# A change to a kernel

A Trainium2 kernel in Tile for eight cores. Each change is traced through the code before it is run; then its result is given, and at the end why.

## The inputs

From the reference program:

~~~python
D_MODEL = 1024
BATCH = 1
SEQ = 1024
DEPTH = 1
N_MIXERS = 2
N_META = 16
FOX_HEADS = 16
FOX_HEAD_DIM = D_MODEL // FOX_HEADS
FOX_Q_BLOCK = 128
HGRN_EXPAND = 128
HGRN_HEADS = D_MODEL // HGRN_EXPAND
HGRN_DK = HGRN_EXPAND
HGRN_DV = D_MODEL // HGRN_HEADS
HGRN_CHUNK = 64
FFN_HIDDEN = -(-8 * D_MODEL // (3 * 256)) * 256
N_FOX = (DEPTH + N_MIXERS - 1) // N_MIXERS
N_HGRN = DEPTH // N_MIXERS
EPS = 1e-6
kernel_name = "fox_hgrn2_interleaved_meta_trunk"
_drawn_inputs = setup_float32
def setup_float32(seed: int = 0) -> dict:
    key = jax.random.key(0)
    ks = jax.random.split(key, 18)
    D = D_MODEL
    nrm = lambda k, shape, fan: jax.random.normal(k, shape, jnp.float32) * fan ** -0.5
    gain = lambda k, shape: 1.0 + 0.02 * jax.random.normal(k, shape, jnp.float32)
    return {
        "x": jax.random.normal(ks[0], (BATCH, SEQ, D), jnp.float32),
        "meta_tokens": jax.random.normal(ks[1], (N_META, D), jnp.float32),
        "attn_norm": gain(ks[2], (DEPTH, D)),
        "ffn_norm": gain(ks[3], (DEPTH, D)),
        "final_norm": gain(ks[4], (D,)),
        "fox_w_in": nrm(ks[5], (N_FOX, D, 4 * D + FOX_HEADS), D),
        "fox_b_f": jax.random.uniform(ks[6], (N_FOX, FOX_HEADS), jnp.float32, 1.0, 4.0),
        "fox_q_norm": gain(ks[7], (N_FOX, FOX_HEAD_DIM)),
        "fox_k_norm": gain(ks[8], (N_FOX, FOX_HEAD_DIM)),
        "fox_w_out": nrm(ks[9], (N_FOX, D, D), D),
        "hgrn_w_in": nrm(ks[10], (N_HGRN, D, 4 * D), D),
        "hgrn_lower_bounds": 0.1 * jax.random.normal(ks[11], (DEPTH, D), jnp.float32),
        "hgrn_g_norm": gain(ks[12], (N_HGRN, HGRN_DV)),
        "hgrn_w_out": nrm(ks[13], (N_HGRN, D, D), D),
        "ffn_w_in": nrm(ks[14], (DEPTH, D, 2 * FFN_HIDDEN), D),
        "ffn_w_out": nrm(ks[15], (DEPTH, FFN_HIDDEN, D), FFN_HIDDEN),
    }
def setup_float32(seed=0):
    import zlib
    import numpy as np
    out = dict(_drawn_inputs(seed))
    spreads = {}
    factors = {'meta_tokens': 3.561,
     'attn_norm': 8.0,
     'ffn_norm': 4.117,
     'final_norm': 2.873,
     'fox_q_norm': 8.0,
     'fox_k_norm': 8.0}
    for name, (base, spread) in spreads.items():
        noise = np.random.default_rng([zlib.crc32(name.encode()), seed]).standard_normal(out[name].shape)
        drawn = base * np.exp(spread * noise) if base else spread * noise
        out[name] = __import__('jax').numpy.asarray(drawn.astype(out[name].dtype))
    for name, factor in factors.items():
        out[name] = (out[name] * factor).astype(out[name].dtype)
    return out
def setup_inputs():
    return {k: jnp.asarray(v).astype(jnp.bfloat16) for k, v in setup_float32(0).items()}
~~~

## The kernel

This version passes the check below. Lines that stand in the diff are not repeated here, as marked.

~~~python
import concourse.bass as bass
import concourse.tile as tile
from concourse import mybir
from concourse.kernels.custom_comms.operand import DstId, remote_transfer
from concourse.libnrt import PhysicalAddress, get_dma_mask_from_physical, logical_to_physical_core_id
BF, F16, F32 = mybir.dt.bfloat16, mybir.dt.float16, mybir.dt.float32
ACT = mybir.ActivationFunctionType
ALU = mybir.AluOpType
AX = mybir.AxisListType
D = 1024
KT = 8
NT = 8
HID = 2816
HB = 22
# ... lines 15 to 20 stand in the diff
    nc = tc.nc
    pid = nc.sync.partition_id()
    x = ins["x"][0]
    meta = ins["meta_tokens"]
    w_in = ins["fox_w_in"][0]
    out = outs[0][0]
    cpool = tc.sbuf_pool(name="const", bufs=1)
    work = tc.sbuf_pool(name="work", bufs=2)
    pp = tc.psum_pool(name="psum", bufs=1)
# ... lines 30 to 62 stand in the diff
        wfi, wfo, wo = {}, [], []
        def load_wfi(b):
            if b < 20:
                for a, o in enumerate((0, HID)):
                    t = cp.tile([128, KT, 512], BF, name="w8", tag="w8", bufs=16)
                    nc.sync.dma_start(out=t[:], in_=wfi_src[:, :, o + b * 128:o + b * 128 + 512])
                    for j in range(4):
                        wfi[a, b + j] = (t, j * 128)
                return
            t = cp.tile([128, KT, 512], BF, name="w8", tag="w8", bufs=16)
            for a, o in enumerate((0, HID)):
                nc.sync.dma_start(out=t[:, :, a * 256:(a + 1) * 256], in_=wfi_src[:, :, o + 20 * 128:o + 22 * 128])
                for j in range(2):
                    wfi[a, 20 + j] = (t, a * 256 + j * 128)
        def load_rows(src, lst, b, e):
# ... lines 78 to 87 stand in the diff
        xown = cp.tile([128, D], BF, name="xown")
        nc.sync.dma_start(out=xown[:], in_=x[bass.ds(pid * 128, 128), :])
        gffn = cp.tile([128, D], BF, name="gffn")
        nc.sync.dma_start(out=gffn[:], in_=ins["ffn_norm"][0:1, :].broadcast_to([128, D]))
        for b in range(4, HB, 4):
            load_wfi(b)
        gfin = cp.tile([128, D], BF, name="gfin")
# ... lines 95 to 105 stand in the diff
        nc.gpsimd.memset(neg_f[:], -1.0 / CS)
        upper = cp.tile([128, 128], F32, name="upper")
        nc.gpsimd.affine_select(out=upper[:], in_=neg_f[:], pattern=[[1, 128]], compare_op=ALU.is_ge,
                                fill=0.0, base=0, channel_multiplier=-1)
        zero_f = cp.tile([128, 128], F32, name="zero_f")
        nc.gpsimd.memset(zero_f[:], 0.0)
        mqk = cp.tile([128, 128], BF, name="mqk")
        nc.gpsimd.affine_select(out=mqk[:], in_=zero_f[:], pattern=[[-1, 128]], compare_op=ALU.is_ge,
                                fill=-1e30, base=0, channel_multiplier=1)
        mkq = cp.tile([128, 128], BF, name="mkq")
        nc.gpsimd.affine_select(out=mkq[:], in_=zero_f[:], pattern=[[1, 128]], compare_op=ALU.is_ge,
# ... lines 117 to 127 stand in the diff
        logf = cp.tile([128, 2, 9], F32, name="logf")
        pre = cp.tile([128, 2, 10], F32, name="pre")
        nc.vector.memset(pre[:, :, 0], 0.0)
        cneg = cp.tile([128, 2, 9], F32, name="cneg")
        vaug = cp.tile([128, 9, 130], BF, name="vaug")
        nc.vector.memset(vaug[:, :, 64:65], 1.0)
        qk = cp.tile([128, 9, 4, 72], F16, name="qk")
        nc.gpsimd.memset(qk[:, :, 0:2, 64:66], 0.0)
        nc.gpsimd.memset(qk[:, :, 0:2, 66:69], CS)
        nc.gpsimd.memset(qk[:, :, 2:4, 64:66], CS)
        kgain = cp.tile([128, 1], F32, name="kgain")
        nc.gpsimd.memset(kgain[:], 1.0)
        wg = cp.tile([128, KT, 514], F16, name="wg", tag="wg_hy")
        def gains(dst):
# ... lines 142 to 217 stand in the diff
            la = wk.tile([128, 2, 5], F32, name="la", tag="la", bufs=2)
            nc.scalar.activation(out=la[:, :, 0:n], in_=z, func=ACT.Abs)
            nc.scalar.activation(out=la[:, :, 0:n], in_=la[:, :, 0:n], func=ACT.Exp, scale=-1.0)
            nc.scalar.activation(out=la[:, :, 0:n], in_=la[:, :, 0:n], func=ACT.Ln, bias=1.0)
            nc.vector.scalar_tensor_tensor(out=logf[:, :, lo:i + 1], in0=z, scalar=0.0, in1=la[:, :, 0:n], op0=ALU.min, op1=ALU.subtract)
            for h in range(2):
                nc.vector.tensor_tensor_scan(out=pre[:, h, lo + 1:i + 2], data0=ones_f[:, 0:n], data1=logf[:, h, lo:i + 1],
                                             initial=pre[:, h, lo:lo + 1], op0=ALU.mult, op1=ALU.add)
        def a_cumsum(lo, i):
            pc = bank()
            pcv = pc[:, 0:18].rearrange("p (h a) -> p h a", h=2)[:, :, lo:i + 1]
            nc.tensor.matmul(pcv, lhsT=upper[:], rhs=logf[:, :, lo:i + 1], start=True, stop=False)
            nc.tensor.matmul(pcv, lhsT=neg_f[:], rhs=pre[:, :, lo:i + 1], start=False, stop=True)
            kc = [qk[:, lo:i + 1, 2:4, 66 + lv].rearrange("p a h -> p h a") for lv in range(3)]
            cn = cneg[:, :, lo:i + 1]
            nc.vector.tensor_copy(kc[0], pcv)
            nc.vector.tensor_tensor(out=kc[1], in0=pcv, in1=kc[0], op=ALU.subtract)
            nc.vector.tensor_tensor(out=cn, in0=pcv, in1=kc[0], op=ALU.subtract)
            nc.vector.tensor_tensor(out=kc[2], in0=cn, in1=kc[1], op=ALU.subtract)
        def a_kTm():
            nc.vector.scalar_tensor_tensor(out=kgain[0:64, :], in0=gqk[:, 0:1], scalar=0.125, in1=gqk[:, 1:2], op0=ALU.mult, op1=ALU.mult)
            pt = bank(F16)
            for h in range(2):
                nc.tensor.transpose(pt[0:NA, h * 16:(h + 1) * 16], qk[0:16, 0, 2 + h, 0:NA], ident[0:16, 0:16])
            nc.vector.tensor_scalar(out=kTm[0:NA].rearrange("p h t -> p (h t)"), in0=pt[0:NA, 0:32], scalar1=kgain[0:NA, :], scalar2=None, op0=ALU.mult)
        def a_qT(g, h):
# ... lines 244 to 261 stand in the diff
                nc.tensor.matmul(pm[:, j * 16:(j + 1) * 16], lhsT=qT[h][:, i * 128:(i + 1) * 128], rhs=kTm[:, h, :], start=True, stop=True)
            nc.vector.reduce_max(mx[:, 0:nt, 0], pm[:, 0:nt * 16].rearrange("p (j k) -> p j k", k=16), axis=AX.X)
            yield
            for j in range(nt):
                i = t0 + j
                n = (i + 1) * 128
                lq = qT[h][:, i * 128:(i + 1) * 128]
                for a in range(0, n, 512):
                    e = min(n, a + 512)
                    b = bank()
                    nc.tensor.matmul(b[:, 0:e - a], lhsT=lq, rhs=kT[h][:, a:e], start=True, stop=e != n)
                    if e == n:
# ... lines 274 to 289 stand in the diff
            po = bank(F32, "po", 2)
            pov = po[:].rearrange("p (i n) -> p i n", n=128)
            qc = qT[h][:, t0 * 128:t0 * 128 + W]
            n_left = [nt + t0 * nt + nt * (nt + 1) // 2]
            def pv(parts):
                for (j, w, q0, off) in parts:
                    kp = w.shape[0]
                    for i4 in range(q0 // 128, nt):
                        n_left[0] -= 1
                        nc.tensor.matmul(pov[:, i4, 0:65], lhsT=w[:, off + i4 * 128 - q0:off + i4 * 128 - q0 + 128],
# ... lines 300 to 306 stand in the diff
            per = 512 // W
            groups = [tuple(range(j, j + per)) for j in range(0, t0, per)]
            groups += [(t0,), (t0 + 1, t0 + 3), (t0 + 2,)] if nt == 4 else [(t0, t0 + 1)]
# ... lines 310 to 316 stand in the diff
                    diag_ = j >= t0
                    nc.tensor.matmul(b[:, off:off + n], lhsT=kT[h][:, j * 128:(j + 1) * 128], rhs=qc[:, q0:W], start=True, stop=not diag_)
                    if diag_:
                        nc.tensor.matmul(b[:, off:off + 128], lhsT=identb[:], rhs=mkq[:], start=False, stop=True)
                    parts.append((j + 1, pT, q0, off))
                    off += n
                nc.scalar.activation(out=pT[:, 0:off], in_=b[:, 0:off], func=ACT.Exp)
                todo.append(parts)
                if len(todo) > 2:
                    pv(todo.pop(0))
                yield
            for t in todo:
                pv(t)
# ... lines 330 to 336 stand in the diff
                nc.vector.scalar_tensor_tensor(out=obuf[:, i, 64 * h:64 * h + 64], in0=pov[:, i4, d0:d0 + 64], scalar=rd[:, i4:i4 + 1],
                                               in1=sig[:, i, 64 * h:64 * h + 64], op0=ALU.mult, op1=ALU.mult)
            yield
        def o_transpose(c):
# ... lines 341 to 416 stand in the diff
            inc = cc.remote_dma_broadcast_einops(orow[:], oT[:].rearrange("p (s t) -> p s t", s=8), remote_sem=recv, rearrange="R p S t -> S p R t")
            cc.wait_inc(recv, inc, acquire=[orow[:]])
        hy = cp.tile([128, 2, 2, 512], F32, name="hy", tag="wg_hy")
        h1, y = hy[:, 0], hy[:, 1]
        hg = cp.tile([128, 2, 512], BF, name="hg", tag="qT0")
        hfT = cp.tile([128, KT, 128], F16, name="hfT", tag="qT1")
        ss2 = cp.tile([128, 4], F32, name="ss2")
        rr = cp.tile([128, 4], F32, name="rr")
        def square(src, k):
            jk = wk.tile([128, 512], BF, name="jk2", tag="jk2", bufs=1)
            nc.scalar.activation(out=jk[:, 0:src.shape[1]], in_=src, func=ACT.Square, accum_out=ss2[:, k:k + 1])
        def fold(k, init):
            nc.vector.tensor_scalar(out=rr[:, k:k + 1], in0=ss2[:, k:k + 1], scalar1=1.0 / D, scalar2=init, op0=ALU.mult, op1=ALU.add)
        def root(k):
            nc.scalar.activation(out=rr[:, k:k + 1], in_=rr[:, k:k + 1], func=ACT.Sqrt)
            nc.vector.reciprocal(rr[:, k:k + 1], rr[:, k:k + 1])
        with tc.manual_schedule(engines={mybir.EngineType.PE, mybir.EngineType.DVE, mybir.EngineType.Activation}):
            busy(16)
            for a in range(2):
                b = bank()
                for kt in range(KT):
                    nc.tensor.matmul(b[:], lhsT=orow[:, kt, :], rhs=wo[kt][0][:, wo[kt][1], a * 512:(a + 1) * 512], start=(kt == 0), stop=(kt == KT - 1))
                nc.vector.tensor_tensor(out=h1[:, a, :], in0=b[:], in1=xown[:, a * 512:(a + 1) * 512], op=ALU.add)
                square(h1[:, a, :], a)
                if a == 0:
                    nc.scalar.preload_act_table(ACT.Sqrt)
                    fold(0, EPS)
                nc.vector.tensor_tensor(out=hg[:, a, :], in0=h1[:, a, :], in1=gffn[:, a * 512:(a + 1) * 512], op=ALU.mult)
            busy(20)
            fold(1, rr[:, 0:1])
            root(1)
            diag = wk.tile([128, 128], F16, name="diag", tag="diag", bufs=1)
            nc.vector.tensor_scalar(out=diag[:], in0=ident[:], scalar1=rr[:, 1:2], scalar2=None, op0=ALU.mult)
            for a in range(2):
                b = bank()
                for j in range(4):
                    nc.tensor.matmul(b[:, j * 128:(j + 1) * 128], lhsT=hg[:, a, j * 128:(j + 1) * 128], rhs=diag[:], start=True, stop=True)
                bv = b[:].rearrange("p (k t) -> p k t", t=128)
                if a:
                    nc.scalar.copy(hfT[:, 4:8, :], bv)
                else:
                    nc.vector.tensor_copy(hfT[:, 0:4, :], bv)
            busy(4)
            act = cp.tile([128, HB, 128], BF, name="act", tag="wraw_act")
            for b0 in range(0, HB, 4):
                n = min(4, HB - b0)
                b = (bank(), bank())
                for j in range(n):
                    for a, o in enumerate((0, HID)):
# ... lines 466 to 472 stand in the diff
            nc.scalar.preload_act_table(ACT.Sqrt)
            yv, hv = y.rearrange("p a n -> p (a n)"), h1.rearrange("p a n -> p (a n)")
            yo = cp.tile([128, 1024], BF, name="yo", tag="kT0")
            cols = ((0, 512), (512, 896), (896, 1024))
            for k, (n0, n1) in enumerate(cols):
                b = bank()
                for k_ in range(HB):
                    nc.tensor.matmul(b[:, 0:n1 - n0], lhsT=act[:, k_, :], rhs=wfo[k_][0][:, wfo[k_][1], n0:n1], start=(k_ == 0), stop=(k_ == HB - 1))
                nc.vector.tensor_tensor(out=yv[:, n0:n1], in0=b[:, 0:n1 - n0], in1=hv[:, n0:n1], op=ALU.add)
                square(yv[:, n0:n1], k)
                nc.vector.tensor_tensor(out=hv[:, n0:n1], in0=yv[:, n0:n1], in1=gfin[:, n0:n1], op=ALU.mult)
                fold(k, rr[:, k - 1:k] if k else EPS)
            root(2)
            for q in (2, 3):
                nc.vector.tensor_scalar(out=yo[:, q * 256:q * 256 + 256], in0=hv[:, q * 256:q * 256 + 256], scalar1=rr[:, 2:3], scalar2=None, op0=ALU.mult)
                q -= 2
                nc.scalar.activation(out=yo[:, q * 256:q * 256 + 256], in_=hv[:, q * 256:q * 256 + 256], func=ACT.Copy, scale=rr[:, 2:3])
        every = [cp.tile([128, 8, 512], BF, name="w8", tag="w8", bufs=16) for _ in range(2)]
        part = [every[q // 2][:, :, (q % 2) * 256:(q % 2) * 256 + 256] for q in range(4)]
        order = (2, 0, 3, 1)
        with tc.collective(replica_groups=[list(range(8))], shared_outs=[e[:] for e in every], sems=4) as cc:
            for arm in tc.SwitchCoreId([mybir.EngineType.Pool], n=256):
                rank = arm.logical % 8
                phys = [logical_to_physical_core_id(arm.logical - rank + r, arm.node_id_4, trn_type="TRN2") for r in range(8)]
                pa = PhysicalAddress.from_phys(phys[0], node_id=arm.node_id_4)
                mask = [get_dma_mask_from_physical(p, phys[0]) for p in phys]
                for q in order:
                    cc.remote_dma_fused([remote_transfer(
                        dst_ids=[DstId(rid=pa.rid, pnc=pa.pnc)], dma_engine_mask=mask[rank], remote_sem=cc.sems[q].sem,
                        src=yo[:, q * 256:q * 256 + 256], dst=part[q][:, rank, :])])
                if rank == 0:
                    for q in order:
                        cc.wait_inc(cc.sems[q], sum(m.bit_count() for m in mask), acquire=[part[q]])
        with tc.If(pid == 0):
            for q in order:
                nc.sync.dma_start(out=out.rearrange("(r p) f -> p r f", p=128)[:, :, q * 256:q * 256 + 256], in_=part[q])
~~~

## The check

Each version is built for the chip and then run in the instruction-level simulator with its race detector on. The run must end, and the outputs must be finite and agree with the reference within bounds. A version can fail by a data race, a semaphore race, a deadlock, NaN or inf, wrong values, a read of memory that it has not written, or a refusal by the build. The simulator fills memory that was never written with NaN and refuses most reads of bytes that still belong to an earlier tile. Tile gives a tile its slot at its first write; tiles of one tag take their slots in the order in which the code first writes them, while other ready work may be reordered; a deadlock over slots is found when the kernel is built.

## Change 1, to the kernel above

~~~diff
--- before.py
+++ after.py
@@ -15,6 +15,19 @@
 EPS = 1e-6
 NA = 69
 CS = 16.0
+ORDER = """
+S2 Z0 S0 Z1 G W1a R0 S1 R2 Z2 Z3 W1b W1c W1d Z4 S4 Z5 S3 Z6 R1 Q2 W2a W2b Z7 R3 W2c W2d N2 R4 Q1 Q4 Q3 V3 S5 V1 N1 Q0 N4
+S7 S6 V4 R5 N3 V2 N0 R7 R6 L0 Q7 q01 S8 V6 C0 R8 g0 Q5 N7 M Q6 Q8 K01 V5 N6 V7 N8 N5 V8 b_0 b_1 b_2 b_3 L1 q10 b_4 K00
+q00 q11 c_0 b_5 C1 a_0 a_1 a_2 b_6 a_3 K10 a_4 e_0 B_0 B_1 c_1 B_2 a_5 K11 c_2 c_3 B_3 c_4 a_6 c_5 c_6 B_4 B_5 A_0 g1
+c_7 c_8 d_0 c_9 A_1 e_1 e_2 A_2 B_6 e_3 c_10 A_3 e_4 C_0 d_1 C_1 A_4 C_2 C_3 d_2 A_5 C_4 e_5 C_5 d_3 C_6 d_4 e_6 A_6 C_7
+E_0 E_1 d_5 C_8 E_2 E_3 d_6 C_9 E_4 D_0 C_10 D_1 E_5 D_2 D_3 O0 E_6 E_7 D_4 D_5 D_6 O1
+"""
+ENGINES = """
+S0=ACT S1=DVE V1=ACT S2=DVE V2=DVE S3=ACT V3=ACT S4=DVE V4=DVE S5=DVE V5=DVE S6=ACT V6=ACT S7=ACT V7=DVE S8=ACT V8=ACT
+w1_0=ACT w1_1=ACT w1_2=DVE w1_3=ACT w1_4=POOL w1_5=DVE w1_6=ACT w1_7=DVE w2_0=ACT w2_1=ACT w2_2=ACT w2_3=POOL w2_4=DVE
+w2_5=DVE w2_6=DVE w2_7=DVE K00=ACT q00=ACT K01=ACT q01=DVE K10=ACT q10=ACT K11=ACT q11=ACT ma=ACT mb=ACT mc=ACT md=DVE
+me=ACT O0=DVE O1=DVE V0=DVE
+"""
 def input_shard_spec():
     return {}
 def kernel(tc, ins, outs):
@@ -30,33 +43,34 @@
     with cpool as cp, work as wk, pp as ps:
         def bank(dt=F32, tag="bk", bufs=6):
             return ps.tile([128, 512 if dt == F32 else 1024], dt, name=tag, tag=tag, bufs=bufs)
-        xg = [cp.tile([128, 4, D], BF, name="w8", tag="w8", bufs=16) for _ in range(2)]
-        xt = [xg[i // 4][:, i % 4, :] for i in range(NT)]
-        def load_x(eng, i, n):
-            eng.dma_start(out=xg[i // 4][:, i % 4:i % 4 + n, :],
-                          in_=x[i * 128:(i + n) * 128, :].rearrange("(j p) d -> p j d", p=128))
-        load_x(nc.scalar, 0, 2)
+        hT = [cp.tile([128, KT, 512], BF, name="w8", tag="w8", bufs=16) for _ in range(2)]
+        hTm = cp.tile([128, KT, 16], BF, name="hTm")
+        def load_xT(eng, t):
+            eng.dma_start_transpose(out=hT[t // 2][:, :, (t % 2) * 256:(t % 2) * 256 + 256], in_=x[t * 256:(t + 1) * 256, :])
+        load_xT(nc.scalar, 0)
+        nc.scalar.dma_start_transpose(out=hTm[:], in_=meta[:, :])
         g12 = cp.tile([8, 128], BF, name="g12")
         nc.scalar.dma_start(out=g12[:], in_=ins["attn_norm"][0].rearrange("(kt p) -> kt p", p=128))
-        xm = cp.tile([16, D], BF, name="xm")
-        nc.scalar.dma_start(out=xm[:], in_=meta[:, :])
-        gqk = cp.tile([64, 2], BF, name="gqk")
-        nc.gpsimd.dma_start(out=gqk[:, 0:1], in_=ins["fox_q_norm"][0].rearrange("(p o) -> p o", o=1))
-        nc.gpsimd.dma_start(out=gqk[:, 1:2], in_=ins["fox_k_norm"][0].rearrange("(p o) -> p o", o=1))
         nc.scalar.preload_act_table_set("natural_log_exp_and_others")
         wraw = cp.tile([128, KT, 514], BF, name="wraw", tag="wraw_act")
         w_src = w_in[:, 0:4 * D].rearrange("(kt p) (s c) -> p kt s c", p=128, s=4)
-        for s in range(4):
-            nc.sync.dma_start(out=wraw[:, :, s * 128:(s + 1) * 128],
-                              in_=w_src[:, :, s, bass.ds(pid * 128, 128)])
-        load_x(nc.sync, 2, 2)
+        def load_w(s, c0):
+            nc.sync.dma_start(out=wraw[:, :, c0:c0 + 128], in_=w_src[:, :, s, bass.ds(pid * 128, 128)])
+        load_w(0, 0)
+        load_w(1, 128)
+        load_xT(nc.sync, 1)
+        load_w(2, 256)
         nc.sync.dma_start(
-            out=wraw[:, :, 512:514],
+            out=wraw[:, :, 384:386],
             in_=w_in[:, bass.ds(pid * 2 + 4 * D, 2)].rearrange("(kt p) n -> p kt n", p=128))
+        load_w(3, 386)
         bfb = cp.tile([128, 2], BF, name="bfb")
         nc.sync.dma_start(out=bfb[:], in_=ins["fox_b_f"][0:1, bass.ds(pid * 2, 2)].broadcast_to([128, 2]))
-        load_x(nc.sync, 4, 2)
-        load_x(nc.sync, 6, 2)
+        load_xT(nc.sync, 2)
+        load_xT(nc.sync, 3)
+        gqk = cp.tile([64, 2], BF, name="gqk")
+        nc.sync.dma_start(out=gqk[:, 0:1], in_=ins["fox_q_norm"][0].rearrange("(p o) -> p o", o=1))
+        nc.sync.dma_start(out=gqk[:, 1:2], in_=ins["fox_k_norm"][0].rearrange("(p o) -> p o", o=1))
         wfi_src = ins["ffn_w_in"][0].rearrange("(kt p) n -> p kt n", p=128)
         wfo_src = ins["ffn_w_out"][0].rearrange("(b p) n -> p b n", p=128)
         wo_src = ins["fox_w_out"][0].rearrange("(kt p) n -> p kt n", p=128)
@@ -78,10 +92,6 @@
             t = cp.tile([128, 4, D], BF, name="w8", tag="w8", bufs=16)
             nc.sync.dma_start(out=t[:, 0:e - b, :], in_=src[:, b:e, :])
             lst.extend((t, j) for j in range(e - b))
-        hT = [cp.tile([128, 4, D], BF, name="w8", tag="w8", bufs=16) for _ in range(2)]
-        for t in hT:
-            nc.vector.memset(t[:, 0, 0:1], 0.0)
-        hTm = cp.tile([128, KT, 16], BF, name="hTm")
         load_wfi(0)
         load_rows(wo_src, wo, 0, 4)
         load_rows(wo_src, wo, 4, 8)
@@ -95,11 +105,15 @@
         nc.sync.dma_start(out=gfin[:], in_=ins["final_norm"].rearrange("(o n) -> o n", o=1).broadcast_to([128, D]))
         for b in range(0, HB, 4):
             load_rows(wfo_src, wfo, b, min(HB, b + 4))
+        zz = cp.tile([128, 256], BF, name="zz")
+        nc.vector.memset(zz[:], 0.0)
         ones_f = cp.tile([128, 128], F32, name="ones_f")
         nc.gpsimd.memset(ones_f[:], 1.0)
+        ones_b = cp.tile([128, 1], BF, name="ones_b")
+        nc.gpsimd.memset(ones_b[:], 1.0)
         ident = cp.tile([128, 128], F16, name="ident")
         identb = cp.tile([128, 128], BF, name="identb")
-        for t in (ident, identb):
+        for t in (identb, ident):
             nc.gpsimd.affine_select(out=t[:], in_=ones_f[:], pattern=[[-1, 128]], compare_op=ALU.is_equal,
                                     fill=0.0, base=0, channel_multiplier=1)
         neg_f = cp.tile([128, 128], F32, name="neg_f")
@@ -117,11 +131,6 @@
                                 fill=-1e30, base=0, channel_multiplier=-1)
         expo = cp.tile([128, 4], F32, name="expo")
         nc.gpsimd.memset(expo[:], -0.5)
-        def rstd(out_ap, ss_ap, n, cols):
-            p = ss_ap.shape[0]
-            tmp = wk.tile([128, 4], F32, name="rs_tmp", tag="rs_tmp", bufs=4)
-            nc.gpsimd.tensor_scalar(out=tmp[0:p, 0:cols], in0=ss_ap, scalar1=1.0 / n, scalar2=EPS, op0=ALU.mult, op1=ALU.add)
-            nc.gpsimd.tensor_tensor(out=out_ap, in0=tmp[0:p, 0:cols], in1=expo[0:p, 0:cols], op=ALU.pow)
         g1 = cp.tile([128, KT], F32, name="g1")
         fbuf = cp.tile([128, 2, 9], F32, name="fbuf")
         nc.vector.memset(fbuf[:, :, 0], 1e4)
@@ -142,76 +151,98 @@
             pt = bank(BF)
             nc.tensor.transpose(pt[:, 0:8], g12[:], identb[0:8, 0:8])
             nc.vector.tensor_copy(dst[:], pt[:, 0:8])
-        def scale_w(c0, c1):
-            for kt in range(KT):
-                nc.vector.tensor_scalar(out=wg[:, kt, c0:c1], in0=wraw[:, kt, c0:c1], scalar1=g1[:, kt:kt + 1], scalar2=None, op0=ALU.mult)
+        on = dict(t.split("=") for t in ENGINES.split())
+        def scaled(which, out, in_, scale):
+            if on[which] == "ACT":
+                nc.scalar.activation(out=out, in_=in_, func=ACT.Copy, scale=scale)
+            else:
+                eng = nc.vector if on[which] == "DVE" else nc.gpsimd
+                eng.tensor_scalar(out=out, in0=in_, scalar1=scale, scalar2=None, op0=ALU.mult)
+        def copied(which, out, in_):
+            if on[which] == "ACT":
+                nc.scalar.copy(out, in_)
+            else:
+                nc.vector.tensor_copy(out, in_)
+        def scale_w(w, z):
+            c0, c1 = ((0, 256), (256, 514))[w - 1]
+            for kt in (2 * z, 2 * z + 1):
+                scaled(f"w{w}_{kt}", wg[:, kt, c0:c1], wraw[:, kt, c0:c1], g1[:, kt:kt + 1])
         qT = [cp.tile([128, 1024], F16, name=f"qT{h}", tag=f"qT{h}") for h in range(2)]
         kT = [cp.tile([128, 1024], F16, name=f"kT{h}", tag=f"kT{h}") for h in range(2)]
         kTm = cp.tile([128, 2, 16], F16, name="kTm")
         for t in (kTm, kT[0], qT[0], kT[1], qT[1]):
-            nc.gpsimd.memset(t[64:128], 0.0)
+            nc.vector.memset(t[64:128], 0.0)
         sig = cp.tile([128, 8, 128], F32, name="sig")
         obuf = cp.tile([128, 8, 128], BF, name="obuf")
         oT = cp.tile([128, 1024], BF, name="oT")
         st_ = {}
-        def busy(n):
+        def busy(n, src=None):
+            src = zz if src is None else src
             b = bank()
             for _ in range(n):
-                nc.tensor.matmul(b[:, 0:256], lhsT=identb[:], rhs=hT[0][:, 0, 0:256], start=True, stop=True)
-        def tile_of(i):
-            return (xm, 16) if i == 0 else (xt[i - 1], 128)
+                nc.tensor.matmul(b[:, 0:256], lhsT=zz[:, 0:128], rhs=src[:, 0:256], start=True, stop=True)
+        def rows(i):
+            return 16 if i == 0 else 128
         def xT(i, kt, n=1):
             if i == 0:
-                return hTm[:, kt:kt + n, :]
-            return hT[kt // 4][:, kt % 4:kt % 4 + n, (i - 1) * 128:i * 128]
+                return hTm[:, kt, :] if n == 1 else hTm[:, kt:kt + n, :]
+            t0 = (i - 1) % 4 * 128
+            h = hT[(i - 1) // 4]
+            return h[:, kt, t0:t0 + 128] if n == 1 else h[:, kt:kt + n, t0:t0 + 128]
+        def a_square(i):
+            sx = wk.tile([128, KT, 128], BF, name="sx", tag="sx", bufs=4)
+            o, a = sx[:, :, 0:rows(i)], xT(i, 0, KT)
+            if on[f"S{i}"] == "ACT":
+                nc.scalar.activation(out=o, in_=a, func=ACT.Square)
+            else:
+                eng = nc.vector if on[f"S{i}"] == "DVE" else nc.gpsimd
+                eng.tensor_tensor(out=o, in0=a, in1=a, op=ALU.mult)
+            st_["x", i] = sx
         def a_stat(i):
-            xx, p = tile_of(i)
-            junk = wk.tile([128, D], BF, name="junk", tag="junk", bufs=1)
-            ss = wk.tile([128, 1], F32, name="ss", tag="ss", bufs=4)
-            nc.scalar.activation(out=junk[0:p, :], in_=xx[0:p, :], func=ACT.Square, accum_out=ss[0:p, :])
-            r = wk.tile([128, 3], F32, name="r", tag="r", bufs=6)
-            rstd(r[0:p, 0:1], ss[0:p, :], D, 1)
-            nc.gpsimd.tensor_scalar(out=r[0:p, 1:2], in0=ss[0:p, :], scalar1=EPS / D, scalar2=EPS * EPS, op0=ALU.mult, op1=ALU.add)
-            nc.gpsimd.tensor_scalar(out=r[0:p, 2:3], in0=r[0:p, 0:1], scalar1=-1.0, scalar2=None, op0=ALU.mult)
+            p, sx = rows(i), st_["x", i]
+            b = bank()
+            for kt in range(KT):
+                nc.tensor.matmul(b[0:p, 0:1], lhsT=sx[:, kt, 0:p], rhs=ones_b[:], start=(kt == 0), stop=(kt == KT - 1))
+            r = wk.tile([128, 4], F32, name="r", tag="r", bufs=9)
+            nc.vector.tensor_scalar(out=r[0:p, 3:4], in0=b[0:p, 0:1], scalar1=1.0 / D, scalar2=EPS, op0=ALU.mult, op1=ALU.add)
+            nc.gpsimd.tensor_tensor(out=r[0:p, 0:1], in0=r[0:p, 3:4], in1=expo[0:p, 0:1], op=ALU.pow)
+            nc.gpsimd.tensor_scalar(out=r[0:p, 1:2], in0=r[0:p, 3:4], scalar1=EPS, scalar2=None, op0=ALU.mult)
+            if i:
+                nc.gpsimd.tensor_scalar(out=r[0:p, 2:3], in0=r[0:p, 0:1], scalar1=-1.0, scalar2=None, op0=ALU.mult)
             st_["r", i] = r
-        def a_transpose(i):
-            xx, p = tile_of(i)
-            bv = bank(BF, "po", 2)[:].rearrange("p (k t) -> p k t", t=128)
-            for kt in range(KT):
-                nc.tensor.transpose(bv[:, kt, 0:p], xx[0:p, kt * 128:(kt + 1) * 128], identb[0:p, 0:p])
-            nc.vector.tensor_copy(xT(i, 0, 4), bv[:, 0:4, 0:p])
-            nc.scalar.copy(xT(i, 4, 4), bv[:, 4:8, 0:p])
+        def values(i, v, f):
+            p, r = rows(i), st_["r", i]
+            scaled(f"V{i}" if i else "V0", vaug[0:p, i, :].rearrange("p (h d) -> p h d", d=65)[:, :, 0:64],
+                   v.rearrange("p (h d) -> p h d", d=64), r[0:p, 0:1])
+            nc.vector.scalar_tensor_tensor(out=fbuf[0:p, :, i], in0=f, scalar=r[0:p, 0:1], in1=bfb[0:p, :], op0=ALU.mult, op1=ALU.add)
         def a_projqk(i):
-            p = tile_of(i)[1]
-            r = st_["r", i]
+            p, r = rows(i), st_["r", i]
+            c0, nc_, nh = (0, 256, 4) if i else (128, 258, 2)
             pj = bank()
             for kt in range(KT):
-                nc.tensor.matmul(pj[0:p, 0:256], lhsT=xT(i, kt), rhs=wg[:, kt, 0:256], start=(kt == 0), stop=(kt == KT - 1))
-            pj4 = pj[0:p, 0:256].rearrange("p (a d) -> p a d", d=64)
+                nc.tensor.matmul(pj[0:p, 0:nc_], lhsT=xT(i, kt), rhs=wg[:, kt, c0:c0 + nc_], start=(kt == 0), stop=(kt == KT - 1))
+            pj4 = pj[0:p, 0:nh * 64].rearrange("p (a d) -> p a d", d=64)
             sq = wk.tile([128, 4, 64], F32, name="sq", tag="sq", bufs=2)
-            nc.scalar.activation(out=sq[0:p], in_=pj4, func=ACT.Square)
-            s4 = wk.tile([128, 4], F32, name="s4", tag="s4", bufs=3)
-            nc.vector.reduce_sum(s4[0:p, :], sq[0:p], axis=AX.X)
-            r4 = wk.tile([128, 4], F32, name="r4", tag="r4", bufs=3)
-            tmp = wk.tile([128, 4], F32, name="rs_tmp", tag="rs_tmp", bufs=4)
-            nc.gpsimd.tensor_scalar(out=tmp[0:p, :], in0=s4[0:p, :], scalar1=1.0 / 64, scalar2=r[0:p, 1:2], op0=ALU.mult, op1=ALU.add)
-            nc.gpsimd.tensor_tensor(out=r4[0:p, :], in0=tmp[0:p, :], in1=expo[0:p, :], op=ALU.pow)
+            nc.scalar.activation(out=sq[0:p, 0:nh], in_=pj4, func=ACT.Square)
+            if i == 0:
+                values(0, pj[0:p, 128:256], pj[0:p, 256:258])
+            s4 = wk.tile([128, 4], F32, name="s4", tag="s4", bufs=9)
+            nc.vector.reduce_sum(s4[0:p, 0:nh], sq[0:p, 0:nh], axis=AX.X)
+            r4 = wk.tile([128, 4], F32, name="r4", tag="r4", bufs=9)
+            tmp = wk.tile([128, 4], F32, name="rs_tmp", tag="rs_tmp", bufs=9)
+            nc.gpsimd.tensor_scalar(out=tmp[0:p, 0:nh], in0=s4[0:p, 0:nh], scalar1=1.0 / 64, scalar2=r[0:p, 1:2], op0=ALU.mult, op1=ALU.add)
+            nc.gpsimd.tensor_tensor(out=r4[0:p, 0:nh], in0=tmp[0:p, 0:nh], in1=expo[0:p, 0:nh], op=ALU.pow)
             st_["p", i] = (pj4, r4)
         def a_projv(i):
-            p = tile_of(i)[1]
-            r = st_["r", i]
             pj = bank()
             for kt in range(KT):
-                nc.tensor.matmul(pj[0:p, 0:258], lhsT=xT(i, kt), rhs=wg[:, kt, 256:514], start=(kt == 0), stop=(kt == KT - 1))
-            nc.vector.tensor_scalar(out=vaug[0:p, i, :].rearrange("p (h d) -> p h d", d=65)[:, :, 0:64],
-                                    in0=pj[0:p, 0:128].rearrange("p (h d) -> p h d", d=64), scalar1=r[0:p, 0:1], scalar2=None, op0=ALU.mult)
-            nc.vector.scalar_tensor_tensor(out=fbuf[0:p, :, i], in0=pj[0:p, 256:258], scalar=r[0:p, 0:1], in1=bfb[0:p, :], op0=ALU.mult, op1=ALU.add)
-            if i:
-                nc.scalar.activation(out=sig[:, i - 1, :], in_=pj[0:p, 128:256], func=ACT.Exp, scale=r[0:p, 2:3])
+                nc.tensor.matmul(pj[:, 0:258], lhsT=xT(i, kt), rhs=wg[:, kt, 256:514], start=(kt == 0), stop=(kt == KT - 1))
+            values(i, pj[:, 0:128], pj[:, 128:130])
+            nc.scalar.activation(out=sig[:, i - 1, :], in_=pj[:, 130:258], func=ACT.Exp, scale=st_["r", i][:, 2:3])
         def a_norm(i):
-            p = tile_of(i)[1]
+            p, nh = rows(i), 4 if i else 2
             pj4, r4 = st_["p", i]
-            nc.vector.tensor_tensor(out=qk[0:p, i, :, 0:64], in0=pj4, in1=r4[0:p, :].unsqueeze(2).broadcast_to([p, 4, 64]), op=ALU.mult)
+            nc.vector.tensor_tensor(out=qk[0:p, i, 4 - nh:4, 0:64], in0=pj4, in1=r4[0:p, 0:nh].unsqueeze(2).broadcast_to([p, nh, 64]), op=ALU.mult)
         def a_logf(lo, i):
             n = i + 1 - lo
             z = fbuf[:, :, lo:i + 1]
@@ -244,18 +275,18 @@
             pt = bank(F16)
             for j in range(4):
                 nc.tensor.transpose(pt[0:NA, j * 128:(j + 1) * 128], qk[:, 1 + 4 * g + j, h, 0:NA], ident[:])
-            nc.scalar.copy(qT[h][0:NA, g * 512:g * 512 + 512], pt[0:NA, 0:512])
+            copied(f"q{g}{h}", qT[h][0:NA, g * 512:g * 512 + 512], pt[0:NA, 0:512])
         def a_kT(g, h):
             pt = bank(F16)
             for j in range(4):
                 nc.tensor.transpose(pt[0:NA, j * 128:(j + 1) * 128], qk[:, 1 + 4 * g + j, 2 + h, 0:NA], ident[:])
-            nc.vector.tensor_scalar(out=kT[h][0:NA, g * 512:g * 512 + 512], in0=pt[0:NA, 0:512], scalar1=kgain[0:NA, :], scalar2=None, op0=ALU.mult)
+            scaled(f"K{g}{h}", kT[h][0:NA, g * 512:g * 512 + 512], pt[0:NA, 0:512], kgain[0:NA, :])
         def gate(g):
             s = sig[:, 4 * g:4 * g + 4, :]
             nc.scalar.activation(out=s, in_=s, func=ACT.Ln, bias=1.0)
             nc.scalar.activation(out=s, in_=s, func=ACT.Exp, scale=-1.0)
-        def p1(h, t0, nt):
-            mx = wk.tile([128, 4, 3], F32, name="mx", tag="mx", bufs=2)
+        def p1(u, h, t0, nt):
+            mx = wk.tile([128, 4, 3], F32, name="mx", tag="mx", bufs=5)
             pm = bank()
             for j in range(nt):
                 i = t0 + j
@@ -274,16 +305,16 @@
                         nc.tensor.matmul(b[:, e - a - 128:e - a], lhsT=identb[:], rhs=mqk[:], start=False, stop=True)
                     nc.vector.reduce_max(mx[:, j, 1 + a // 512:2 + a // 512], b[:, 0:e - a], axis=AX.X)
                     yield
-            m = wk.tile([128, 4], F32, name="m", tag="m", bufs=2)
+            m = wk.tile([128, 4], F32, name="m", tag="m", bufs=5)
             nc.vector.reduce_max(m[:, 0:nt], mx[:, 0:nt, 0:2 + t0 // 4], axis=AX.X)
-            nm = wk.tile([128, 4, 2], F16, name="nm", tag="nm", bufs=2)
+            nm = wk.tile([128, 4, 2], F16, name="nm", tag="nm", bufs=5)
             nc.vector.tensor_scalar(out=nm[:, 0:nt, 0], in0=m[:, 0:nt], scalar1=-1.0 / CS, scalar2=None, op0=ALU.mult)
             nc.vector.scalar_tensor_tensor(out=nm[:, 0:nt, 1], in0=m[:, 0:nt], scalar=-1.0 / CS, in1=nm[:, 0:nt, 0], op0=ALU.mult, op1=ALU.subtract)
             yield
             pt = bank(F16)
             for j in range(nt):
                 nc.tensor.transpose(pt[64:66, j * 128:(j + 1) * 128], nm[:, j, :], ident[:])
-            nc.vector.tensor_copy(qT[h][64:66, t0 * 128:(t0 + nt) * 128], pt[64:66, 0:nt * 128])
+            copied("m" + u, qT[h][64:66, t0 * 128:(t0 + nt) * 128], pt[64:66, 0:nt * 128])
             yield
         def p2(h, t0, nt):
             v0, W = 64 * h, nt * 128
@@ -300,7 +331,7 @@
                                          rhs=vaug[0:kp, j, v0:v0 + 65], start=(j == 0 and i4 == 0), stop=(n_left[0] == 0))
             b = bank()
             nc.tensor.matmul(b[0:16, 0:W], lhsT=kTm[:, h, :], rhs=qc, start=True, stop=True)
-            pTm = wk.tile([16, 512], BF, name="pTm", tag="pTm", bufs=2)
+            pTm = wk.tile([16, 512], BF, name="pTm", tag="pTm", bufs=5)
             nc.scalar.activation(out=pTm[:, 0:W], in_=b[0:16, 0:W], func=ACT.Exp)
             todo = [[(0, pTm, 0, 0)]]
             yield
@@ -310,7 +341,7 @@
             for grp in groups:
                 b = bank()
                 off, parts = 0, []
-                pT = wk.tile([128, 512], BF, name="pT", tag="pT", bufs=6)
+                pT = wk.tile([128, 512], BF, name="pT", tag="pT", bufs=9)
                 for j in grp:
                     q0 = max(0, 128 * (j - t0))
                     n = W - q0
@@ -330,7 +361,7 @@
                 yield
             assert n_left[0] == 0
             dcol, d0 = (64, 0) if h == 0 else (0, 1)
-            rd = wk.tile([128, 4], F32, name="rd", tag="rd", bufs=2)
+            rd = wk.tile([128, 4], F32, name="rd", tag="rd", bufs=5)
             nc.vector.reciprocal(rd[:, 0:nt], pov[:, 0:nt, dcol])
             for i4 in range(nt):
                 i = t0 + i4
@@ -341,76 +372,31 @@
             pt = bank(BF)
             for i4 in range(4):
                 nc.tensor.transpose(pt[:, i4 * 128:(i4 + 1) * 128], obuf[:, 4 * c + i4, :], identb[:])
-            nc.vector.tensor_copy(oT[:, c * 512:(c + 1) * 512], pt[:, 0:512])
-        def piece(g):
-            return lambda: next(g)
-        def emit(*steps):
-            for st in steps:
-                if isinstance(st, tuple):
-                    g, n = st
-                    if n:
-                        for _ in range(n):
-                            next(g)
-                    else:
-                        for _ in g:
-                            pass
+            copied(f"O{c}", oT[:, c * 512:(c + 1) * 512], pt[:, 0:512])
+        units = dict(a=(0, 0, 4), b=(1, 0, 4), c=(0, 4, 4), d=(1, 4, 2), e=(1, 6, 2))
+        gens = {u: p1(u, *v) for u, v in units.items()}
+        gens.update((u.upper(), p2(*v)) for u, v in units.items())
+        spans = ((0, 4), (5, 8))
+        steps = dict(G=lambda: gains(g1), M=a_kTm)
+        for i in range(9):
+            steps.update({f"S{i}": lambda i=i: a_square(i), f"R{i}": lambda i=i: a_stat(i), f"Q{i}": lambda i=i: a_projqk(i),
+                          f"N{i}": lambda i=i: a_norm(i), f"V{i}": lambda i=i: a_projv(i)})
+        for w in (1, 2):
+            for z in range(4):
+                steps[f"W{w}{'abcd'[z]}"] = lambda w=w, z=z: scale_w(w, z)
+        for g in range(2):
+            steps.update({f"L{g}": lambda g=g: a_logf(*spans[g]), f"C{g}": lambda g=g: a_cumsum(*spans[g]),
+                          f"g{g}": lambda g=g: gate(g), f"O{g}": lambda g=g: o_transpose(g)})
+            for h in range(2):
+                steps.update({f"K{g}{h}": lambda g=g, h=h: a_kT(g, h), f"q{g}{h}": lambda g=g, h=h: a_qT(g, h)})
+        with tc.manual_schedule(engines={mybir.EngineType.PE, mybir.EngineType.DVE, mybir.EngineType.Activation, mybir.EngineType.Pool}):
+            for name in ORDER.split():
+                if name[0] == "Z":
+                    busy(3)
+                elif name[1:2] == "_":
+                    next(gens[name[0]])
                 else:
-                    st()
-        def mix(g, f, ng=0):
-            k = 0
-            while ng == 0 or k < ng:
-                if next(f, StopIteration) is StopIteration:
-                    return
-                if next(g, StopIteration) is StopIteration:
-                    return
-                k += 1
-        with tc.manual_schedule(engines={mybir.EngineType.PE, mybir.EngineType.DVE, mybir.EngineType.Activation, mybir.EngineType.Pool}):
-            gains(g1)
-            a_transpose(1)
-            a_stat(1)
-            a_transpose(2)
-            a_stat(2)
-            a_transpose(0)
-            a_stat(0)
-            scale_w(0, 256)
-            a_projqk(0)
-            a_projqk(1)
-            scale_w(256, 514)
-            a_transpose(3)
-            a_stat(3)
-            for i in range(9):
-                if 1 <= i and i + 3 < 9:
-                    a_transpose(i + 3)
-                if i >= 2:
-                    a_projqk(i)
-                if i == 6:
-                    a_cumsum(0, 4)
-                a_projv(i)
-                if i >= 1:
-                    a_norm(i - 1)
-                if i == 4:
-                    a_logf(0, 4)
-                if 1 <= i and i + 3 < 9:
-                    a_stat(i + 3)
-                if i == 7:
-                    a_kTm()
-                    a_kT(0, 0)
-                    a_qT(0, 0)
-            a0, b0, c0, d0, d2 = p1(0, 0, 4), p1(1, 0, 4), p1(0, 4, 4), p1(1, 4, 2), p1(1, 6, 2)
-            A0, B0, C0, D0, D2 = p2(0, 0, 4), p2(1, 0, 4), p2(0, 4, 4), p2(1, 4, 2), p2(1, 6, 2)
-            emit((a0, 2), lambda: a_logf(5, 8), (a0, 1), lambda: a_kT(0, 1), lambda: a_qT(0, 1), lambda: a_norm(8), (a0, 3),
-                 lambda: a_cumsum(5, 8), (b0, 2), (a0, 0), (b0, 1), lambda: a_qT(1, 0), (b0, 1), lambda: gate(0),
-                 (A0, 2), (b0, 2), (A0, 1), lambda: a_kT(1, 0), (b0, 0), (A0, 1), lambda: a_kT(1, 1), lambda: a_qT(1, 1))
-            emit((c0, 2), (A0, 0))
-            mix(B0, c0, 6)
-            emit(lambda: gate(1), (c0, 1), (d0, 2), (c0, 0))
-            emit((B0, 0))
-            mix(C0, d0, 3)
-            emit((d2, 1), (d0, 0), lambda: o_transpose(0))
-            mix(C0, d2, 4)
-            emit((D0, 2), (d2, 0), (D0, 2), (C0, 0), (D0, 0))
-            emit((D2, 0))
-            o_transpose(1)
+                    steps[name]()
         orow = cp.tile([128, 8, 128], BF, name="orow")
         with tc.collective(replica_groups=[list(range(8))], shared_outs=[orow[:]], sems=1) as cc:
             (recv,) = cc.sems
@@ -466,7 +452,7 @@
                         wt, w0 = wfi[a, b0 + j]
                         for kt in range(KT):
                             nc.tensor.matmul(b[a][:, j * 128:(j + 1) * 128], lhsT=wt[:, kt, w0:w0 + 128], rhs=hfT[:, kt, :], start=(kt == 0), stop=(kt == KT - 1))
-                sg = wk.tile([128, 512], F32, name="sg", tag="sg", bufs=2)
+                sg = wk.tile([128, 512], F32, name="sg", tag="sx", bufs=4)
                 nc.scalar.activation(out=sg[:, 0:n * 128], in_=b[0][:, 0:n * 128], func=ACT.Silu)
                 nc.vector.tensor_tensor(out=act[:, b0:b0 + n, :], in0=b[1][:, 0:n * 128].rearrange("p (j t) -> p j t", t=128),
                                         in1=sg[:, 0:n * 128].rearrange("p (j t) -> p j t", t=128), op=ALU.mult)
~~~

### Trace

1. The diff, hunk by hunk.
 - `ORDER` and `ENGINES` strings are added.
 - The loads of `x` and `meta` become `dma_start_transpose` into `hT` (tag `w8`) and `hTm`. `wraw` columns are re-laid as q, k, v, f, gate. `gqk` moves to the sync queue.
 - The old `hT`, `xg`, `xm` and `junk` go. `zz` and `ones_b` are added. `rstd` goes.
 - `scaled`, `copied`, `scale_w`, `busy`, `xT`, `a_square`, `a_stat`, `values`, `a_projqk`, `a_projv`, `a_norm` are new or rewritten.
 - K, q, m and O copies get a chosen engine. Several `bufs` grow.
 - The step driver is replaced by a loop over `ORDER`. `sg` joins tag `sx`.

2. Loads. `load_xT(t)` writes `hT[t // 2][:, :, (t % 2) * 256 ...+256]`: t=0 and 1 fill columns 0:256 and 256:512 of tile 0, t=2 and 3 the same of tile 1. Both tiles are wholly written. `xT(5)` reads `hT[1]`, columns 0:128, which are x rows 512..639. The shapes [256,1024] to [128,8,256] and [16,1024] to [128,8,16] agree under the kt-major split. The Trainium skill's DMA page asks for HWDGE, a 2-byte dtype, an SBUF destination and a partition multiple of 16; bf16 from scalar and sync, with 256 and 16 rows, meets these.

3. Do the scalar and sync transposes run together and corrupt each other? The same page warns of silent corruption from two streams. Here Tile owns the ordering and serializes transposes on different streams, and transposes against remote sends. Closed.

4. `wraw` columns: q 0:128, k 128:256, v 256:384, f 384:386, gate 386:514. `a_projv` takes 256:514, so v is 0:128, f 128:130, gate 130:258, as `values(i, pj[:, 0:128], pj[:, 128:130])` and the Exp read. `a_projqk(0)` takes 128:386: k 0:128, v 128:256, f 256:258, matching `values(0, pj[0:p, 128:256], pj[0:p, 256:258])`. `scale_w` covers 0:256 and 256:514, and kt runs 0..7 over z=0..3.

5. Statistics. `sx[:, kt, 0:p]` against `ones_b` sums squares over all 1024 features into b[0:p,0:1]. `r3 = ss/D + EPS`, `r0 = r3^-0.5`, `r1 = EPS*r3`, equal to the old ss·EPS/D + EPS². `r2 = -r0` exists only for i>0, and only `a_projv` (i≥1) reads it. Squares rounded to bf16 and summed in fp32 lose little. Pool touches only `r`, `expo`, `tmp`, `s4`, `r4`, `wraw` and `wg`: no PSUM. The only POOL entries are w1_4 and w2_3, both SBUF, so the rule that GpSimd cannot reach PSUM holds.

6. Keys. `on` is asked for S0..8, V0..8, w1_0..7, w2_0..7, K and q for each g,h, ma..me, O0 and O1. Every one stands in `ENGINES`. `C0` is the cumsum and `C_0` the generator, separated by `name[1:2] == "_"`; `Z` names go to `busy`.

7. Does a generator run short or over? Units a, b: 1+4+1+1 = 7 yields; c: 1+8+2 = 11; d, e: 1+4+2 = 7. A, B: 1+3+2+1 = 7; C: 1+7+2+1 = 11; D: 1+3+2+1 = 7; E: 1+4+2+1 = 8. `ORDER` holds a_0..6, b_0..6, c_0..10, d_0..6, e_0..6, A_0..6, B_0..6, C_0..10, D_0..6, E_0..7. They match.

8. Read before written, early part.
 - Q2 follows W1a..d. Q0, V3 and V1 follow W2d.
 - Each Q and V follows its R: R1 before Q1, R3 before Q3, R6 before V6 and Q6, R8 before Q8.
 - L0 needs fbuf 0..4: V3, V1, Q0, V4, V2 all precede it.
 - q01 needs N1..N4: N2, N1, N4, N3 precede.
 - M needs C0 and N0: both precede. M also writes `kgain`, which K01 uses later.
 - g0 follows V1..V4.
 - L1 follows V8; C1 follows L1.
 N0 writes `qk[0:16, 0, 2:4, 0:64]`; the unused q slots of tile 0 are never transposed.

9. Later part. b (head 1, tiles 0..3) needs q01 and K01: present. c_0 needs q10: before it. c_1 needs K00, before it. c_2 takes keys 512:640, so K10: "a_3 K10 a_4 ... c_2". K10 follows C1. e_0 needs q11; e_1 needs K01, and K11 for its second chunk is earlier too. a_0 needs q00, and a_1 needs K00: both earlier. Each second pass follows its first: B_0 after b_6, A_0 after a_6, C_0 after c_10, E_0 after e_6, D_0 after d_6. g1 precedes the last C step. O0 follows A_6 and B_6; O1 follows C_10, E_7 and D_6.

10. Can PSUM slots deadlock? Tag `bk` has 6. Readers stand in the step of the write, except `pj` from Q to N. Held: Q1, Q4, Q3 make 3; N1 leaves 2, Q0 makes 3, then N4, N3, N0 empty it. Later Q7, Q5 make 2, N7 leaves 1, Q6 and Q8 make 3. One transient bank besides gives 4 of 6. Tag `po` has 2, first written at step 2 of each unit: B with A (A_2 before B_6), then A with C (C_2 before A_6), C with E, then E with D (D_2 after C_10). Never three.

11. SBUF slots. `sx` has 4: S2, S0, minus R0, S1, minus R2, S4, S3 gives 3; later S5, S7, S6 gives 3. `pT` has 9 and each unit keeps at most 2 between steps, 3 within one; three units give at most 7. `r`, `s4`, `r4`, `tmp` have 9 for nine tiles; `mx`, `m`, `nm`, `pTm`, `rd` have 5 for five units. Tag `w8` is written 2 `hT`, 2 wfi, 2 wo, 9 wfi, 6 wfo, 2 `every` = 23; the 17th and 18th take `hT` slots once the projections end, and the rest follow wo and the first wfi releases. No needed load stands behind the waiting wfo loads on sync.

12. Space, in padded bytes per partition. Const:
 - w8 131072, wraw_act 8224, wg_hy 8224, qT/kT 8192, sig/obuf/oT 8192, orow 2048, xown/gffn/gfin 6144: 172096.
 - qk 5184, vaug 2368, hTm and g12 512, zz 512, ones_f 512, idents 512, the three F32 squares 1536, masks 512: 11648.
 - Small ones: 704. Total 184448.
 Work: sx 8192, sq 2048, r/s4/r4/tmp 1152, la 128, mx 320, m and nm 320, pTm 5120, pT 9216, rd 160, jk2 1024, diag 256: 27936. Sum 212384, against about 212,800 (224 KiB less 16 KiB and small reserves). It fits by about 400 bytes, unless the builder holds something more. This is a narrow margin.

13. Small operands. `busy` reads `zz`, memset by DVE before the block. The rows 69:128 of qT, kT and kTm come from the DVE memset of 64:128, which precedes the block. Activation Copy with a `[P,1]` scale, also used by the final normalization, is a listed form; Square and Copy sit as cheap fillers beside exp and ln, so no table is missing. `sg` needs 2048 bytes, exactly the `sx` slot. ACT and DVE both read `pj` in Q0 and V; Tile orders same-bank accesses by two engines.

14. Weighing. No ordering, slot or index fault was found. The riskiest new access is `hT` through the transposing loads on two queues, closed by the column split in `load_xT` and by Tile's serialization; the space total is the remaining doubt, at about 400 bytes. The forecast is that the version passes; a refusal for space would be the likeliest failure.

Verdict before the run: it passes the check (chance of passing: 83 in 100).

### Result

The version passed the check.

## Why change 1 passed

A near version deadlocked:

~~~text
concourse.bass_interp.DeadlockException: Deadlock detected!
Tile mx_820 (needed by I-824, InstTensorReduce from kernel.py::291) is waiting for a slot of tag 'mx' (without tag= or offset=, a tile's tag is its name) of pool 'work' (bufs=2); all of that tag's slots are held by mx_766, mx_785.
Tile w8_166 (needed by I-167, InstDMACopy from kernel.py::93) is waiting for a slot of tag 'w8' (without tag= or offset=, a tile's tag is its name) of pool 'const' (bufs=16); all of that tag's slots are held by w8_127, w8_129, w8_131, w8_133, w8_139, w8_141, w8_143, w8_145, w8_147, w8_149, w8_151, w8_153, w8_155, w8_160, w8_162, w8_164.
[cut]
~~~

From that version to this one (the hunks that bear on the fault; 7 others are left out):

~~~diff
--- before.py
+++ after.py
@@ -284,5 +287,5 @@
             nc.scalar.activation(out=s, in_=s, func=ACT.Exp, scale=-1.0)
         def p1(u, h, t0, nt):
-            mx = wk.tile([128, 4, 3], F32, name="mx", tag="mx", bufs=2)
+            mx = wk.tile([128, 4, 3], F32, name="mx", tag="mx", bufs=5)
             pm = bank()
             for j in range(nt):
~~~

The order string interleaves first-pass units more deeply than the old driver, so a tile stays live across steps of other units. `mx` is first written in step 0 of a unit and last read by the `m` reduction, step 5 of a, b, d and e and step 9 of c. `ORDER` has c_0 before b_5, then a_0, and places "a_4 e_0" before a_5 and long before c_9, so c, a and e need three slots together; c, e and d do so again at d_0.

With `bufs=2` the write of `mx` at e_0 waits for slots that free only at a_5 and c_9. `tc.manual_schedule` keeps the vector engine in written order, so both reductions stand behind that write. The message says this: `mx_820` waits, held by `mx_766` and `mx_785`, by order likely c and a. The `w8_166` line follows from the stall: its 16 holders fit 2 wfi, 2 wo, 9 wfi and 3 wfo tiles, whose readers come after the block.

`bufs=5` gives every unit a slot. The earlier kernel had `bufs=2` safely, since its `emit` and `mix` calls never left more than two first passes unfinished at once. The deciding rule is from the message: a first write waits while every slot of its tag is held.

On a chip. No chip run of this version is shown, and a pass in the simulator leaves that open.

The trace in hindsight. The forecast was right. Step 11 decided it: `mx`, `m`, `nm`, `pTm`, `rd` have 5 slots for five units, so no order of units can exhaust them; it did not count the `mx` peak, which is 3. Step 5 is false in "Pool touches only `r`, `expo`, `tmp`, `s4`, `r4`, `wraw` and `wg`": `scaled` on Pool also reads `g1`, which is SBUF, so its conclusion stands. The generator counts of step 7, the 23 `w8` tiles and the 212384 bytes recount correctly. The pass settles the space doubt of step 12 for this builder, and step 3's transposes in the simulator only. Step 3 rested on Tile's stated serialization. The holders of `w8` in the near run fit step 11's claim that the 17th and 18th tiles take the `hT` slots.

To carry over. When a manual order interleaves generators that each hold a pool tile between steps, count for every tag the tiles live from first write to last read at each point of that order, and compare the peak with `bufs`.
